# A change to a kernel

A Trainium2 kernel in Tile. Each change is traced through the code before it is run; then its result is given, and at the end why.

## The inputs

From the reference program:

~~~python
D_MODEL = 1024
BATCH = 1
SEQ = 1024
DEPTH = 2
N_EVEN = (DEPTH + 1) // 2
N_ODD = DEPTH // 2
QBLK = 128
EPS = 1e-6
MASK_VALUE = -1e30
A_WIDTH = D_MODEL // 2
A_HEAD_DIM = 64
A_HEADS = A_WIDTH // (2 * A_HEAD_DIM)
B_WIDTH = D_MODEL - A_WIDTH
POOL_WINDOWS = (2, 4, 8, 16)
B_GROUPS = len(POOL_WINDOWS)
B_GROUP_DIM = B_WIDTH // B_GROUPS
AB_IN = 3 * A_WIDTH + B_WIDTH
C_HEAD_DIM = 64
C_Q_HEADS = D_MODEL // C_HEAD_DIM
C_KV_HEADS = 2
C_GROUP = C_Q_HEADS // C_KV_HEADS
C_WINDOW = 128
C_IN = (C_Q_HEADS + 2 * C_KV_HEADS) * C_HEAD_DIM
D_FF = 2816
CONV_W = 3
kernel_name = "hybrid_diffattn_pool_swa_sink_convffn"
_drawn_inputs = setup_inputs
def setup_inputs(seed: int = 0) -> dict:
    key = jax.random.key(seed)
    ks = jax.random.split(key, 24)
    f32 = jnp.float32
    nrm = lambda k, shape, s: jax.random.normal(k, shape, f32) * s
    return {
        "x": nrm(ks[0], (BATCH, SEQ, D_MODEL), 1.0),
        "ab_norm": 1.0 + nrm(ks[1], (N_EVEN, D_MODEL), 0.02),
        "ab_w_in": nrm(ks[2], (N_EVEN, D_MODEL, AB_IN), D_MODEL ** -0.5),
        "a_q_norm": 1.0 + nrm(ks[3], (N_EVEN, A_HEAD_DIM), 0.02),
        "a_k_norm": 1.0 + nrm(ks[4], (N_EVEN, A_HEAD_DIM), 0.02),
        "a_lambda": nrm(ks[5], (N_EVEN, 4, A_HEAD_DIM), 0.1),
        "a_sub_norm": 1.0 + nrm(ks[6], (N_EVEN, 2 * A_HEAD_DIM), 0.02),
        "b_w_group": nrm(ks[7], (N_EVEN, B_GROUPS, B_GROUP_DIM, B_GROUP_DIM), B_GROUP_DIM ** -0.5),
        "b_scale": 1.0 + nrm(ks[8], (N_EVEN, B_WIDTH), 0.1),
        "ab_w_out": nrm(ks[9], (N_EVEN, A_WIDTH + B_WIDTH, D_MODEL), (A_WIDTH + B_WIDTH) ** -0.5),
        "c_norm": 1.0 + nrm(ks[10], (N_ODD, D_MODEL), 0.02),
        "c_w_in": nrm(ks[11], (N_ODD, D_MODEL, C_IN), D_MODEL ** -0.5),
        "c_q_norm": 1.0 + nrm(ks[12], (N_ODD, C_HEAD_DIM), 0.02),
        "c_k_norm": 1.0 + nrm(ks[13], (N_ODD, C_HEAD_DIM), 0.02),
        "c_sinks": nrm(ks[14], (N_ODD, C_Q_HEADS), 0.5),
        "c_w_out": nrm(ks[15], (N_ODD, C_Q_HEADS * C_HEAD_DIM, D_MODEL), (C_Q_HEADS * C_HEAD_DIM) ** -0.5),
        "f_norm": 1.0 + nrm(ks[16], (DEPTH, D_MODEL), 0.02),
        "f_w_up": nrm(ks[17], (DEPTH, D_MODEL, 2 * D_FF), D_MODEL ** -0.5),
        "f_conv": nrm(ks[18], (DEPTH, CONV_W, 2 * D_FF), CONV_W ** -0.5),
        "f_conv_b": nrm(ks[19], (DEPTH, 2 * D_FF), 0.02),
        "f_w_down": nrm(ks[20], (DEPTH, D_FF, D_MODEL), D_FF ** -0.5),
    }
def setup_inputs(seed=0):
    import zlib
    import numpy as np
    out = dict(_drawn_inputs(seed))
    spreads = {}
    factors = {'a_q_norm': 5.07,
     'a_k_norm': 6.421,
     'a_sub_norm': 5.006,
     'c_norm': 8.0,
     'c_q_norm': 8.0,
     'c_k_norm': 8.0,
     'f_norm': 3.395,
     'f_conv_b': 3.419,
     'c_sinks': 64.0}
    for name, (base, spread) in spreads.items():
        noise = np.random.default_rng([zlib.crc32(name.encode()), seed]).standard_normal(out[name].shape)
        drawn = base * np.exp(spread * noise) if base else spread * noise
        out[name] = __import__('jax').numpy.asarray(drawn.astype(out[name].dtype))
    for name, factor in factors.items():
        out[name] = (out[name] * factor).astype(out[name].dtype)
    return out
~~~

## The kernel

This version passes the check below.

~~~python
import math
from contextlib import ExitStack
import numpy as np
import concourse.bacc as _bacc
import concourse.bass as bass
import concourse.tile as tile
from concourse import mybir
from concourse.bass_utils import run_bass_kernel_spmd as _run
from concourse._compat import with_exitstack
F32 = mybir.dt.float32
F32R = mybir.dt.float32r
I32 = mybir.dt.int32
AF = mybir.ActivationFunctionType
ALU = mybir.AluOpType
AX = mybir.AxisListType
P = 128
D = 1024
S = 1024
ND = D // P
NB = S // P
HALF = 512
NF = 22
EPS = 1e-6
BIG = 1e30
AH = 4
LAM_INIT = 0.8 - 0.6 * math.exp(-0.3 * 0)
WINDOWS = (2, 4, 8, 16)
NG = 4
PAR_NORM = 0
PAR_AQ, PAR_AK, PAR_SUB, PAR_CQ, PAR_CK = 32, 33, 34, 35, 36
PAR_BS = 37
PAR_SINK = 41
PAR_N = 57
class Trunk:
    def __init__(self, ctx, tc, I, out):
        self.tc, self.nc, self.I, self.out = tc, tc.nc, I, out
        mk = lambda name, bufs, **k: ctx.enter_context(tc.tile_pool(name=name, bufs=bufs, **k))
        self.pc = mk("const", 1)
        self.pa = mk("acts", 1)
        self.pw = mk("weights", 1)
        self.pt = mk("small", 4)
        self.ps = mk("psum", 1, space=bass.MemoryType.PSUM)
        self.pd = mk("spill", 1, space=bass.MemoryType.DRAM)
        self.n = 0
    BUFS = {"x": 8, "xg": 16, "g": 9, "t": 5, "wr": 2, "ws": 8}
    def big(self, tag, dt=F32, shape=(P, 1024)):
        self.n += 1
        return self.pa.tile(list(shape), dt, name=f"{tag}_{self.n}", tag=tag, bufs=self.BUFS[tag])
    def half(self, dt=F32, shape=(P, 512)):
        self.n += 1
        return self.pa.tile(list(shape), dt, name=f"hf_{self.n}", tag="hf", bufs=4)
    def small(self, cols, tag, dt=F32, bufs=2):
        self.n += 1
        return self.pt.tile([P, cols], dt, name=f"{tag}_{self.n}", tag=tag, bufs=bufs)
    BANKS = {"s": 3, "q": 3, "d": 2}
    def bank(self, tag="q"):
        self.n += 1
        return self.ps.tile([P, 512], F32, name=f"ps{tag}_{self.n}", tag="ps" + tag, bufs=self.BANKS[tag])
    def mm3(self, out, pairs):
        k = 0
        n = 3 * len(pairs)
        for (ah, al), (bh, bl) in pairs:
            for a, b in ((ah, bh), (ah, bl), (al, bh)):
                self.nc.tensor.matmul(out, a, b, start=(k == 0), stop=(k == n - 1))
                k += 1
    def urgent(self):
        return self.tc.high_priority(offset=4000)
    def split(self, raw, hi, lo, eng=None):
        nc = self.nc
        nc.scalar.activation(hi, raw, AF.Copy)
        (eng or nc.vector).tensor_tensor(out=lo, in0=raw, in1=hi.bitcast(F32), op=ALU.subtract)
    def weave(self, main, side, rate):
        credit = 0.0
        for cost in main:
            credit += cost * rate
            while credit > 0:
                step = next(side, None)
                if step is None:
                    break
                credit -= step
    @staticmethod
    def drain(gen):
        for _ in gen:
            pass
    def load_split(self, src, tag="ws", shape=(P, 1024)):
        nc = self.nc
        raw = self.big("wr", F32, shape)
        nc.sync.dma_start(raw[:], src)
        hi = self.big(tag, F32R, shape)
        lo = self.big(tag, F32R, shape)
        with self.urgent():
            self.split(raw[:], hi[:], lo[:], nc.gpsimd)
        return hi, lo
    def rsqrt(self, out, z, cols):
        nc = self.nc
        seed = self.small(cols, "seed", I32, bufs=1)
        nc.vector.tensor_scalar(seed[:], z.bitcast(I32), -0.5, float(0x5F3759DF), ALU.mult, ALU.add)
        zh = self.small(cols, "zh", bufs=1)
        nc.vector.tensor_scalar(zh[:], z, -0.5, None, ALU.mult)
        y = seed[:].bitcast(F32)
        for it in range(3):
            t = self.small(cols, "nt", bufs=1)
            nc.vector.tensor_tensor(out=t[:], in0=y, in1=y, op=ALU.mult)
            nc.vector.tensor_tensor(out=t[:], in0=t[:], in1=zh[:], op=ALU.mult)
            if it < 2:
                yn = self.small(cols, "ny")
                dst = yn[:]
            else:
                dst = out
            nc.vector.scalar_tensor_tensor(
                out=dst, in0=t[:], scalar=1.5, in1=y, op0=ALU.add, op1=ALU.mult)
            y = dst
    def setup(self):
        nc, I = self.nc, self.I
        c = lambda name, cols, dt=F32: self.pc.tile([P, cols], dt, name=name, tag=name)
        self.par = c("par", PAR_N)
        nc.sync.dma_start(self.par[:], I["params"])
        self.idn = c("idn", P)
        nc.sync.dma_start(self.idn[:], I["ident"])
        self.cnt = c("cnt", 16)
        nc.sync.dma_start(self.cnt[:], I["counts"])
        nc.vector.reciprocal(self.cnt[:], self.cnt[:])
        self.gq = c("gq", 2)
        nc.vector.tensor_scalar(self.gq[:, 0:1], self.par[:, PAR_AQ:PAR_AQ + 1], -0.125, None, ALU.mult)
        nc.vector.tensor_scalar(self.gq[:, 1:2], self.par[:, PAR_CQ:PAR_CQ + 1], -0.125, None, ALU.mult)
        self.subg = c("subg", 1)
        nc.vector.tensor_scalar(
            self.subg[:], self.par[:, PAR_SUB:PAR_SUB + 1], 1.0 - LAM_INIT, None, ALU.mult)
        self.nsink = c("nsink", 16)
        nc.vector.tensor_scalar(
            self.nsink[:], self.par[:, PAR_SINK:PAR_SINK + 16], -1.0, None, ALU.mult)
        lam = self.half()
        nc.sync.dma_start(lam[:, :256], I["lam"])
        lp = lam[:, :256].rearrange("p (a b d) -> p a b d", a=2, b=2)
        pv = lam[:, 256:384].rearrange("p (a d) -> p a d", a=2)
        nc.vector.tensor_tensor(out=pv, in0=lp[:, :, 0, :], in1=lp[:, :, 1, :], op=ALU.mult)
        ls = c("lamsum", 2)
        nc.vector.tensor_reduce(ls[:], pv, axis=AX.X, op=ALU.add)
        le = c("lamexp", 2)
        nc.scalar.activation(le[:], ls[:], AF.Exp)
        self.neglam = c("neglam", 1)
        nc.vector.scalar_tensor_tensor(
            out=self.neglam[:], in0=le[:, 1:2], scalar=LAM_INIT, in1=le[:, 0:1],
            op0=ALU.subtract, op1=ALU.subtract)
    def norm_begin(self, idx):
        self.nidx = idx
        self.nxg = [(self.big("xg", F32R), self.big("xg", F32R)) for _ in range(ND)]
        self.nacc = [None, None]
        self.nr = self.small(NB, "r", bufs=2)
        self.nrbc = self.big("rbc")
    BUFS["rbc"] = 1
    def norm_feed(self, d, h, x):
        nc = self.nc
        sl = slice(h * HALF, (h + 1) * HALF)
        g = self.par[:, PAR_NORM + 8 * self.nidx + d:PAR_NORM + 8 * self.nidx + d + 1]
        hi, lo = self.nxg[d]
        nc.scalar.activation(hi[:, sl], x, AF.Copy, scale=g)
        nc.vector.scalar_tensor_tensor(
            out=lo[:, sl], in0=x, scalar=g, in1=hi[:, sl].bitcast(F32), op0=ALU.mult, op1=ALU.subtract)
        sq = self.half()
        nc.scalar.activation(sq[:], x, AF.Square)
        if d == 0:
            self.nacc[h] = sq
        else:
            acc = self.nacc[h]
            nc.gpsimd.tensor_tensor(out=acc[:], in0=acc[:], in1=sq[:], op=ALU.add)
    def norm_stats(self, h):
        nc = self.nc
        acc = self.nacc[h]
        pt = self.bank()
        for b in range(4):
            nc.tensor.transpose(pt[:, b * P:(b + 1) * P], acc[:, b * P:(b + 1) * P], self.idn[:])
        ms = self.small(4, "ms")
        nc.vector.tensor_reduce(ms[:], pt[:].rearrange("p (b f) -> p b f", b=4), axis=AX.X, op=ALU.add)
        z = self.small(4, "z")
        nc.vector.tensor_scalar(z[:], ms[:], 1.0 / D, EPS, ALU.mult, ALU.add)
        r = self.nr[:, 4 * h:4 * h + 4]
        self.rsqrt(r, z[:], 4)
        pb = self.bank()
        for b in range(4):
            nc.tensor.matmul(
                pb[:, b * P:(b + 1) * P],
                self.nr[:, 4 * h + b:4 * h + b + 1].to_broadcast([P, P]), self.idn[:],
                start=True, stop=True)
        nc.scalar.activation(self.nrbc[:, h * HALF:(h + 1) * HALF], pb[:], AF.Copy)
    def norm_done(self):
        return self.nxg, self.nr, self.nrbc
    def contract(self, ws, gs, x, after=None):
        nc = self.nc
        order = [(d, h) for d in range(ND) for h in range(2)]
        if after is not None:
            order = [(d, h) for h in range(2) for d in range(ND)]
        for d, h in order:
                yield 0.65 * len(ws)
                po = self.bank("dq"[d % 2])
                self.mm3(po[:], [((wh[:, d * P:(d + 1) * P], wl[:, d * P:(d + 1) * P]), g(h))
                                 for (wh, wl), g in zip(ws, gs)])
                xs = x[d][:, h * HALF:(h + 1) * HALF]
                with self.urgent():
                    nc.vector.tensor_tensor(out=xs, in0=po[:], in1=xs, op=ALU.add)
                if after is not None:
                    after(d, h, xs)
                    if d == ND - 1:
                        after(None, h, None)
    def ffn(self, layer, x, norm, after, begin=lambda: None):
        nc, I = self.nc, self.I
        xg, r, rbc = norm
        self.n += 1
        conv = self.pc.tile([P, 8 * NF], F32, name=f"conv_{self.n}", tag="conv", bufs=1)
        nc.sync.dma_start(conv[:], I["conv"][layer])
        def up_weights(i):
            return [self.load_split(I["w_up"][layer, 2 * i + k]) for k in range(2)]
        def convolve(ps, f):
            cw = lambda k: conv[:, 4 * f + k:4 * f + k + 1]
            hr = self.big("t")
            for h in range(2):
                sl = slice(h * HALF, (h + 1) * HALF)
                nc.vector.tensor_tensor(out=hr[:, sl], in0=ps[h][:], in1=rbc[:, sl], op=ALU.mult)
            c = self.big("t")
            nc.scalar.activation(c[:], hr[:], AF.Identity, bias=cw(3), scale=cw(2))
            nc.vector.scalar_tensor_tensor(
                out=c[:, 1:], in0=hr[:, :S - 1], scalar=cw(1), in1=c[:, 1:], op0=ALU.mult, op1=ALU.add)
            nc.vector.scalar_tensor_tensor(
                out=c[:, 2:], in0=hr[:, :S - 2], scalar=cw(0), in1=c[:, 2:], op0=ALU.mult, op1=ALU.add)
            return c
        def up(i, w):
            pss = [[None, None], [None, None]]
            order = [(0, 0), (1, 0), (0, 1), (1, 1)] if i == 0 else [(0, 0), (0, 1), (1, 0), (1, 1)]
            for k, h in order:
                wh, wl = w[k]
                sl = slice(h * HALF, (h + 1) * HALF)
                pss[k][h] = self.bank("s")
                self.mm3(pss[k][h][:], [((wh[:, d * P:(d + 1) * P], wl[:, d * P:(d + 1) * P]),
                                          (xg[d][0][:, sl], xg[d][1][:, sl])) for d in range(ND)])
            cg = convolve(pss[0], 2 * i)
            th = self.big("t")
            nc.scalar.activation(th[:], cg[:], AF.Tanh, scale=0.5)
            nc.vector.scalar_tensor_tensor(
                out=th[:], in0=th[:], scalar=1.0, in1=cg[:], op0=ALU.add, op1=ALU.mult)
            cu = convolve(pss[1], 2 * i + 1)
            nc.vector.scalar_tensor_tensor(
                out=cu[:], in0=th[:], scalar=0.5, in1=cu[:], op0=ALU.mult, op1=ALU.mult)
            gh, gl = self.big("g", F32R), self.big("g", F32R)
            self.split(cu[:], gh[:], gl[:])
            return gh, gl
        def acc(g):
            gh, gl = g
            return lambda h: (gh[:, h * HALF:(h + 1) * HALF], gl[:, h * HALF:(h + 1) * HALF])
        def down_weights(i):
            return [self.load_split(I["w_down"][layer, i + k]) for k in range(2)]
        steps = [("up", 0), ("up", 1)]
        for i in range(0, NF - 4, 2):
            steps += [("up", i + 2), ("down", i), ("up", i + 3)]
        steps += [("up", NF - 2), ("up", NF - 1), ("down", NF - 4), ("down", NF - 2)]
        load = {"up": up_weights, "down": down_weights}
        gs = {}
        w = load["up"](0)
        for n, (kind, i) in enumerate(steps):
            wn = load[steps[n + 1][0]](steps[n + 1][1]) if n + 1 < len(steps) else None
            if kind == "up":
                gs[i] = up(i, w)
            else:
                last = i == NF - 2
                if last:
                    begin()
                self.drain(self.contract(w, [acc(gs[i]), acc(gs[i + 1])], x, after if last else None))
            w = wn
    def in_weights(self, src):
        return [self.load_split(src[k], shape=(P, 4, 256)) for k in range(2)]
    def in_tokens(self, w, xg, b):
        po = self.bank("d")
        out = po[:, 0:256]
        n = 0
        for d in range(ND):
            wh, wl = w[d // 4]
            xh, xl = (t[:, b * P:(b + 1) * P] for t in xg[d])
            for a, m in ((xh, wh), (xh, wl), (xl, wh)):
                self.nc.tensor.matmul(out, a, m[:, d % 4, :], start=(n == 0), stop=(n == 23))
                n += 1
        return out, po[:, 256:]
    def head_stats(self, po, sq, ms, raw):
        nc = self.nc
        with self.urgent():
            nc.scalar.activation(raw, po, AF.Copy)
            nc.scalar.activation(sq, po, AF.Square)
            nc.vector.tensor_reduce(
                ms, sq.rearrange("p (g e) -> p g e", e=64), axis=AX.X, op=ALU.add)
    def head_norm(self, ms, r, k, raws, blocks):
        nc = self.nc
        cols = NB * k
        msv = ms[:].rearrange("p (b k) -> p b k", k=k)
        rb = r[:, :, None].to_broadcast([P, NB, k])
        z = self.small(cols, "hz", bufs=1)
        zv = z[:].rearrange("p (b k) -> p b k", k=k)
        nc.vector.tensor_tensor(out=zv, in0=msv, in1=rb, op=ALU.mult)
        nc.vector.tensor_tensor(out=zv, in0=zv, in1=rb, op=ALU.mult)
        nc.vector.tensor_scalar(z[:], z[:], 1.0 / 64, EPS, ALU.mult, ALU.add)
        R = self.small(cols, "hr", bufs=1)
        self.rsqrt(R[:], z[:], cols)
        Rv = R[:].rearrange("p (b k) -> p b k", k=k)
        nc.vector.tensor_tensor(out=Rv, in0=Rv, in1=rb, op=ALU.mult)
        for i, raw in enumerate(raws):
            v = raw[:].rearrange("p (b k e) -> p b k e", b=blocks, k=k)
            nc.vector.tensor_tensor(
                out=v, in0=v,
                in1=Rv[:, i * blocks:(i + 1) * blocks, :, None].to_broadcast([P, blocks, k, 64]),
                op=ALU.mult)
    def stack_q(self, get, gain, dsts):
        nc = self.nc
        for h in range(2):
            pt = self.bank()
            for b in range(4):
                nc.tensor.transpose(pt[:, b * P:(b + 1) * P], get(4 * h + b), self.idn[:])
            sl = slice(h * HALF, (h + 1) * HALF)
            for m, dst in enumerate(dsts):
                rows, other = slice(m * 64, (m + 1) * 64), slice((1 - m) * 64, (2 - m) * 64)
                nc.scalar.activation(dst[rows, sl], pt[rows, :], AF.Copy, scale=gain[rows, :])
                nc.vector.scalar_tensor_tensor(
                    out=dst[other, sl], in0=pt[rows, :], scalar=gain[rows, :], in1=dst[rows, sl].bitcast(F32),
                    op0=ALU.mult, op1=ALU.subtract)
    def stack_k(self, get, gain, his, lo):
        nc = self.nc
        for h in range(2):
            pt = self.bank()
            for b in range(4):
                nc.tensor.transpose(pt[:, b * P:(b + 1) * P], get(4 * h + b), self.idn[:])
            sl = slice(h * HALF, (h + 1) * HALF)
            for m, hi in enumerate(his):
                rows, other = slice(m * 64, (m + 1) * 64), slice((1 - m) * 64, (2 - m) * 64)
                nc.scalar.activation(hi[rows, sl], pt[rows, :], AF.Copy, scale=gain[rows, :])
                nc.scalar.activation(hi[other, sl], pt[rows, :], AF.Copy, scale=gain[rows, :])
                nc.vector.scalar_tensor_tensor(
                    out=lo[rows, sl], in0=pt[rows, :], scalar=gain[rows, :], in1=hi[rows, sl].bitcast(F32),
                    op0=ALU.mult, op1=ALU.subtract)
    def scores(self, out, m, q, k, qs, ks):
        nc = self.nc
        his, lo = k
        rows = slice(m * 64, (m + 1) * 64)
        nc.tensor.matmul(out, q[:, qs], his[m][:, ks], start=True, stop=False)
        nc.tensor.matmul(out, q[rows, qs], lo[rows, ks], start=False, stop=True)
    def project_qk(self, w, norm, raws):
        xg, r, _ = norm
        raws += [self.big("x"), self.big("x")]
        ms = self.small(NB * 4, "hms", bufs=2)
        for b in range(NB):
            po, sq = self.in_tokens(w, xg, b)
            self.head_stats(po, sq, ms[:, 4 * b:4 * b + 4],
                            raws[b // 4][:, (b % 4) * 256:(b % 4 + 1) * 256])
            if b == NB - 1:
                self.head_norm(ms, r, 4, raws, 4)
            yield 2.6
    def project_v(self, w, norm, raws):
        xg, r, _ = norm
        raws += [self.big("x"), self.big("x")]
        for b in range(NB):
            po, _ = self.in_tokens(w, xg, b)
            with self.urgent():
                self.nc.scalar.activation(
                    raws[b // 4][:, (b % 4) * 256:(b % 4 + 1) * 256], po, AF.Copy, scale=r[:, b:b + 1])
            yield 2.6
    def split_v(self, raws):
        vs = []
        for i in range(4):
            v = self.big("g", F32R, (P, 2, 2, 2, P))
            src = raws[i // 2][:, (i % 2) * 512:(i % 2 + 1) * 512].rearrange("p (b h e) -> p b h e", b=2, h=2)
            for b in range(2):
                hi, lo = v[:, b, :, 0, :], v[:, b, :, 1, :]
                self.split(src[:, b], hi, lo)
            vs.append(v)
        return vs
    def a_attend(self, h, raws, vs, o):
        nc, I = self.nc, self.I
        tab = self.big("t")
        nc.sync.dma_start(tab[:], I["tab_a"][h])
        q = [self.big("g", F32R) for _ in range(2)]
        k = ([self.big("g", F32R) for _ in range(2)], self.big("g", F32R))
        get = lambda o: (lambda b: raws[b // 4][:, (b % 4) * 256 + o:(b % 4) * 256 + o + P])
        self.stack_q(get(0), self.gq[:, 0:1], q)
        self.stack_k(get(P), self.par[:, PAR_AK:PAR_AK + 1], *k)
        yield 8.0
        ms = self.small(NB, "oms")
        r0 = self.small(NB, "r0")
        for j in range(NB):
            n = (j + 1) * P
            l = self.small(2, "l")
            ps = []
            for m in range(2):
                p = self.big("t")
                low = 3e38
                for c in range(0, n, HALF):
                    w = min(HALF, n - c)
                    e = max(w, 256)
                    s = self.bank("s")
                    self.scores(s[:, :e], m, q[m], k, slice(j * P, (j + 1) * P), slice(c, c + e))
                    mn = self.small(1, "mn")
                    nc.vector.tensor_tensor_reduce(
                        out=p[:, c:c + w], in0=s[:, :w], in1=tab[:, S - n + c:S - n + c + w],
                        scale=1.0, scalar=low, op0=ALU.add, op1=ALU.min, accum_out=mn[:])
                    low = mn[:]
                nc.scalar.activation(p[:, :n], p[:, :n], AF.Exp, bias=mn[:], scale=-1.0,
                                     accum_out=l[:, m:m + 1])
                ps.append(p)
                yield 0.3 + 0.14 * (j + 1)
            rl = self.small(2, "rl")
            nc.vector.reciprocal(rl[:], l[:])
            nc.vector.tensor_copy(r0[:, j:j + 1], rl[:, 0:1])
            al = self.small(1, "al")
            nc.vector.scalar_tensor_tensor(
                out=al[:], in0=l[:, 0:1], scalar=self.neglam[:], in1=rl[:, 1:2],
                op0=ALU.mult, op1=ALU.mult)
            at = ps[0]
            nc.vector.scalar_tensor_tensor(
                out=at[:, :n], in0=ps[1][:, :n], scalar=al[:], in1=at[:, :n], op0=ALU.mult, op1=ALU.add)
            po = self.bank()
            for c in range(0, n, HALF):
                w = min(HALF, n - c)
                pt = self.bank()
                for kb in range(w // P):
                    nc.tensor.transpose(
                        pt[:, kb * P:(kb + 1) * P], at[:, c + kb * P:c + (kb + 1) * P], self.idn[:])
                th, tl = self.half(F32R), self.half(F32R)
                self.split(pt[:, :w], th[:, :w], tl[:, :w])
                for kb in range(w // P):
                    b = c // P + kb
                    v = vs[b // 2][:, b % 2, h % 2].rearrange("p t e -> p (t e)")
                    for t, tt in enumerate((th, tl)):
                        nc.tensor.matmul(po[:, :256], tt[:, kb * P:(kb + 1) * P], v,
                                         start=(b == 0 and t == 0), stop=(b == j and t == 1))
            ob = o[:, j * P:(j + 1) * P]
            nc.vector.tensor_reduce(
                ob, po[:, :256].rearrange("p (t e) -> p e t", t=2), axis=AX.X, op=ALU.add)
            nc.scalar.activation(po[:, 256:384], ob, AF.Square, accum_out=ms[:, j:j + 1])
            yield 0.8 + 0.28 * (j + 1)
        z = self.small(NB, "oz")
        nc.vector.tensor_tensor(out=z[:], in0=ms[:], in1=r0[:], op=ALU.mult)
        nc.vector.tensor_tensor(out=z[:], in0=z[:], in1=r0[:], op=ALU.mult)
        nc.vector.tensor_scalar(z[:], z[:], 1.0 / P, EPS, ALU.mult, ALU.add)
        R = self.small(NB, "oR")
        self.rsqrt(R[:], z[:], NB)
        nc.vector.tensor_tensor(out=R[:], in0=R[:], in1=r0[:], op=ALU.mult)
        ov = o[:].rearrange("p (b e) -> p b e", b=NB)
        nc.vector.tensor_tensor(
            out=ov, in0=ov, in1=R[:, :, None].to_broadcast([P, NB, P]), op=ALU.mult)
        for c in range(2):
            pt = self.bank()
            for b in range(4):
                nc.tensor.transpose(pt[:, b * P:(b + 1) * P], ov[:, 4 * c + b, :], self.idn[:])
            nc.scalar.activation(o[:, c * HALF:(c + 1) * HALF], pt[:], AF.Copy, scale=self.subg[:])
        yield 3.0
    def a_pool(self, g, w, wg, norm, dst):
        nc = self.nc
        xg, _, rbc = norm
        wh, wl = w
        u = self.big("x")
        for h in range(2):
            sl = slice(h * HALF, (h + 1) * HALF)
            pu = self.bank("s")
            self.mm3(pu[:], [((wh[:, d * P:(d + 1) * P], wl[:, d * P:(d + 1) * P]),
                              (xg[d][0][:, sl], xg[d][1][:, sl])) for d in range(ND)])
            nc.vector.tensor_tensor(out=u[:, sl], in0=pu[:], in1=rbc[:, sl], op=ALU.mult)
        win = WINDOWS[g]
        s, step = u, 1
        while step < win:
            t = self.big("t")
            nc.vector.tensor_tensor(out=t[:, step:], in0=s[:, step:], in1=s[:, :S - step], op=ALU.add)
            nc.scalar.activation(t[:, :step], s[:, :step], AF.Copy)
            s, step = t, 2 * step
        nc.vector.tensor_tensor(
            out=s[:, :win - 1], in0=s[:, :win - 1], in1=self.cnt[:, :win - 1], op=ALU.mult)
        nc.vector.scalar_tensor_tensor(
            out=s[:, win - 1:], in0=s[:, win - 1:], scalar=1.0 / win, in1=u[:, win - 1:],
            op0=ALU.mult, op1=ALU.subtract)
        nc.vector.tensor_tensor(
            out=s[:, :win - 1], in0=s[:, :win - 1], in1=u[:, :win - 1], op=ALU.subtract)
        ph, pl = self.big("g", F32R), self.big("g", F32R)
        self.split(s[:], ph[:], pl[:])
        m = self.big("t")
        gh, gl = (t[:, g * P:(g + 1) * P] for t in wg)
        for h in range(2):
            sl = slice(h * HALF, (h + 1) * HALF)
            po = self.bank()
            self.mm3(po[:], [((gh, gl), (ph[:, sl], pl[:, sl]))])
            nc.scalar.activation(m[:, sl], po[:], AF.Copy, scale=self.par[:, PAR_BS + g:PAR_BS + g + 1])
        nc.sync.dma_start(dst, m[:])
    def load_x(self, src):
        x = [self.big("x") for _ in range(ND)]
        for h in range(2):
            for d in range(ND):
                sl = slice(h * HALF, (h + 1) * HALF)
                self.nc.sync.dma_start(x[d][:, sl], src[d * P:(d + 1) * P, sl])
        return x
    def halves(self, t):
        hi, lo = t
        return lambda h: (hi[:, h * HALF:(h + 1) * HALF], lo[:, h * HALF:(h + 1) * HALF])
    def split_mix(self, m, tag):
        hi, lo = self.big(tag, F32R), self.big(tag, F32R)
        self.split(m[:], hi[:], lo[:], self.nc.gpsimd)
        return hi, lo
    def layer_a(self, w, norm, bd, after):
        I = self.I
        nc = self.nc
        raw = self.half()
        nc.sync.dma_start(raw[:], I["w_group"])
        wg = (self.half(F32R), self.half(F32R))
        self.split(raw[:], wg[0][:], wg[1][:])
        for g in range(4):
            wn = self.load_split(I["a_u"][g + 1]) if g < 3 else self.in_weights(I["a_qk"][0])
            self.a_pool(g, w, wg, norm, bd[g * P:(g + 1) * P, :])
            w = wn
        qk = [[] for _ in range(AH)]
        va, vb = [], []
        wv = self.in_weights(I["a_v"][0])
        self.drain(self.project_qk(w, norm, qk[0]))
        w = self.in_weights(I["a_qk"][1])
        self.drain(self.project_v(wv, norm, va))
        def dense():
            wn = self.in_weights(I["a_v"][1])
            yield from self.project_qk(w, norm, qk[1])
            w2 = self.in_weights(I["a_qk"][2])
            yield from self.project_v(wn, norm, vb)
            w3 = self.in_weights(I["a_qk"][3])
            yield from self.project_qk(w2, norm, qk[2])
            yield from self.project_qk(w3, norm, qk[3])
        side = dense()
        mixes = []
        vs = self.split_v(va)
        for h in range(AH - 1):
            mixes.append(self.big("x"))
            if h == 2:
                vs = self.split_v(vb)
            self.weave(self.a_attend(h, qk[h], vs, mixes[h]), side, (0.95, 0.95, 0.8)[h])
        self.drain(side)
        def project_out():
            am = [self.split_mix(mixes[i], "xg") for i in range(2)]
            m2.append(self.split_mix(mixes[2], "xg"))
            x.extend(self.load_x(I["xT"]))
            yield from self.contract([self.load_split(I["a_out"][i]) for i in range(2)],
                                     [self.halves(m) for m in am], x)
            for k in (4, 6):
                ws = [self.load_split(I["a_out"][k + i]) for i in range(2)]
                bm = []
                for i in range(2):
                    raw = self.big("wr")
                    nc.sync.dma_start(raw[:], bd[(k - 4 + i) * P:(k - 3 + i) * P, :])
                    bm.append(self.split_mix(raw, "xg"))
                yield from self.contract(ws, [self.halves(m) for m in bm], x)
        x, m2 = [], []
        side = project_out()
        o3 = self.big("rbc")
        self.weave(self.a_attend(3, qk[3], vs, o3), side, 1.3)
        m3 = self.split_mix(o3, "g")
        ws = [self.load_split(I["a_out"][2 + i]) for i in range(2)]
        self.drain(side)
        self.norm_begin(1)
        self.drain(self.contract(ws, [self.halves(m) for m in (m2[0], m3)], x, after))
        return x
    def c_project_kv(self, w, norm):
        nc = self.nc
        xg, r, _ = norm
        raw = self.big("x")
        ms = self.small(NB * 2, "hms", bufs=2)
        vh, vl = self.big("g", F32R), self.big("g", F32R)
        for b in range(NB):
            po, sq = self.in_tokens(w, xg, b)
            sl = slice(b * P, (b + 1) * P)
            self.head_stats(po[:, :P], sq[:, :P], ms[:, 2 * b:2 * b + 2], raw[:, sl])
            nc.scalar.activation(vh[:, sl], po[:, P:], AF.Copy, scale=r[:, b:b + 1])
            nc.vector.scalar_tensor_tensor(
                out=vl[:, sl], in0=po[:, P:], scalar=r[:, b:b + 1], in1=vh[:, sl].bitcast(F32),
                op0=ALU.mult, op1=ALU.subtract)
        self.head_norm(ms, r, 2, [raw], NB)
        k = ([self.big("g", F32R) for _ in range(2)], self.big("g", F32R))
        self.stack_k(lambda b: raw[:, b * P:(b + 1) * P], self.par[:, PAR_CK:PAR_CK + 1], *k)
        return k, (vh, vl)
    def c_attend(self, g, raws, k, v, o):
        nc, I = self.nc, self.I
        tab = self.big("t")
        nc.sync.dma_start(tab[:], I["tab_c"][g])
        tabv = tab[:].rearrange("p (i c) -> p i c", i=4)
        q = [self.big("g", F32R) for _ in range(4)]
        for t in range(2):
            get = lambda b: raws[b // 4][:, (b % 4) * 256 + t * P:(b % 4) * 256 + (t + 1) * P]
            self.stack_q(get, self.gq[:, 1:2], (q[t], q[2 + t]))
        yield 5.0
        for j in range(NB):
            p = self.big("t")
            sv = [self.bank("s") for _ in range(2)]
            pv = p[:].rearrange("p (i c) -> p i c", i=4)
            c0 = 0 if j == 0 else (j - 1) * P
            w = P if j == 0 else 2 * P
            mn = self.small(4, "cmn")
            l = self.small(4, "cl")
            for i in range(4):
                self.scores(sv[i // 2][:, (i % 2) * 256:(i % 2 + 1) * 256], i // 2, q[i], k,
                            slice(j * P, (j + 1) * P), slice(c0, c0 + 256))
                nc.vector.tensor_tensor_reduce(
                    out=pv[:, i, :w], in0=sv[i // 2][:, (i % 2) * 256:(i % 2) * 256 + w], in1=tabv[:, i, 256 - w:], scale=1.0,
                    scalar=self.nsink[:, 4 * g + i:4 * g + i + 1], op0=ALU.add, op1=ALU.min,
                    accum_out=mn[:, i:i + 1])
                nc.scalar.activation(pv[:, i, :w], pv[:, i, :w], AF.Exp, bias=mn[:, i:i + 1],
                                     scale=-1.0, accum_out=l[:, i:i + 1])
            es = self.small(4, "es")
            nc.vector.tensor_tensor(
                out=es[:], in0=mn[:], in1=self.par[:, PAR_SINK + 4 * g:PAR_SINK + 4 * g + 4], op=ALU.add)
            nc.scalar.activation(es[:], es[:], AF.Exp)
            nc.vector.tensor_tensor(out=l[:], in0=l[:], in1=es[:], op=ALU.add)
            rl = self.small(4, "crl")
            nc.vector.reciprocal(rl[:], l[:])
            nc.vector.tensor_tensor(
                out=pv[:, :, :w], in0=pv[:, :, :w],
                in1=rl[:, :, None].to_broadcast([P, 4, w]), op=ALU.mult)
            po = self.bank()
            nk = w // P
            for kv in range(2):
                pt = self.bank()
                for kb in range(nk):
                    for t in range(2):
                        nc.tensor.transpose(
                            pt[:, (2 * kb + t) * P:(2 * kb + t + 1) * P],
                            pv[:, 2 * kv + t, kb * P:(kb + 1) * P], self.idn[:])
                th, tl = self.half(F32R), self.half(F32R)
                self.split(pt[:, :2 * w], th[:, :2 * w], tl[:, :2 * w])
                sl = lambda kb: slice((c0 // P + kb) * P, (c0 // P + kb + 1) * P)
                ts = lambda kb: slice(kb * 256, (kb + 1) * 256)
                self.mm3(po[:, kv * 256:(kv + 1) * 256],
                         [((v[0][:, sl(kb)], v[1][:, sl(kb)]), (th[:, ts(kb)], tl[:, ts(kb)]))
                          for kb in range(nk)])
            oc = slice((j % 4) * P, (j % 4 + 1) * P)
            for kv in range(2):
                rows = slice(64 * kv, 64 * kv + 64)
                nc.scalar.activation(
                    o[j // 4][rows, :, oc],
                    po[rows, kv * 256:(kv + 1) * 256].rearrange("p (t q) -> p t q", t=2), AF.Copy)
            yield 4.0
    def layer_c(self, norm, xd, after):
        I = self.I
        k, v = self.c_project_kv(self.in_weights(I["c_kv"]), norm)
        qs = [[] for _ in range(NG)]
        w0 = self.in_weights(I["c_q"][0])
        self.drain(self.project_qk(w0, norm, qs[0]))
        def dense():
            for g in range(1, NG):
                yield from self.project_qk(self.in_weights(I["c_q"][g]), norm, qs[g])
        shape = (P, 2, HALF)
        def split_o(o, tag):
            hs = []
            for h in range(2):
                hi, lo = self.big(tag, F32R, shape), self.big(tag, F32R, shape)
                self.split(o[h][:], hi[:], lo[:], self.nc.gpsimd)
                hs.append((hi, lo))
            return [(lambda h, t=t: (hs[h][0][:, t, :], hs[h][1][:, t, :])) for t in range(2)]
        side = dense()
        os = []
        for g in range(NG - 1):
            os.append([self.big("x", F32, shape) for _ in range(2)])
            self.weave(self.c_attend(g, qs[g], k, v, os[g]), side, 0.6)
        self.drain(side)
        x, sp = [], []
        def project_out():
            sp.extend(split_o(os[g], "xg") for g in range(NG - 1))
            x.extend(self.load_x(xd))
            for g in range(NG - 1):
                ws = [self.load_split(I["c_out"][2 * g + t]) for t in range(2)]
                yield from self.contract(ws, sp[g], x)
        side = project_out()
        o3 = [self.big("rbc", F32, shape), self.big("t", F32, shape)]
        self.weave(self.c_attend(3, qs[3], k, v, o3), side, 1.5)
        g3 = split_o(o3, "g")
        ws = [self.load_split(I["c_out"][6 + t]) for t in range(2)]
        self.drain(side)
        self.norm_begin(3)
        self.drain(self.contract(ws, g3, x, after))
        return x
    def feed(self, spill=None):
        def after(d, h, xs):
            if d is None:
                self.norm_stats(h)
            else:
                self.norm_feed(d, h, xs)
                if spill is not None:
                    self.nc.sync.dma_start(spill[d * P:(d + 1) * P, h * HALF:(h + 1) * HALF], xs)
        return after
    def run(self):
        w = self.load_split(self.I["a_u"][0])
        self.setup()
        xd = self.pd.tile([D, S], F32, name="xd", tag="xd")
        x = self.load_x(self.I["xT"])
        self.norm_begin(0)
        f = self.feed()
        for h in range(2):
            for d in range(ND):
                f(d, h, x[d][:, h * HALF:(h + 1) * HALF])
            f(None, h, None)
        bd = self.pd.tile([512, S], F32, name="bd", tag="bd")
        x = self.layer_a(w, self.norm_done(), bd, self.feed())
        norm = self.norm_done()
        self.ffn(0, x, norm, self.feed(xd), lambda: self.norm_begin(2))
        x = self.layer_c(self.norm_done(), xd, self.feed())
        norm = self.norm_done()
        def store(d, h, xs):
            if d is not None:
                self.nc.sync.dma_start(
                    self.out[d * P:(d + 1) * P, h * HALF:(h + 1) * HALF], xs)
        self.ffn(1, x, norm, store)
@with_exitstack
def trunk_kernel(ctx: ExitStack, tc: tile.TileContext, I, out):
    Trunk(ctx, tc, I, out).run()
def _constants():
    p = np.arange(P, dtype=np.float64)[:, None]
    tab_a = np.zeros((AH, P, S), np.float32)
    rel = p + (S - P) - np.arange(S)[None, :]
    for h in range(AH):
        slope = 2.0 ** (-8.0 * (h + 1) / AH)
        tab_a[h] = np.where(rel >= 0, slope * rel, BIG)
    rel = P + p - np.arange(2 * P)[None, :]
    valid = (rel >= 0) & (rel < P)
    tab_c = np.zeros((NG, P, 4, 2 * P), np.float32)
    for g in range(NG):
        for i in range(4):
            hd = 8 * (i // 2) + 2 * g + i % 2
            slope = np.float32(2.0 ** (-8.0 * (hd + 1) / 16))
            tab_c[g, :, i] = np.where(valid, slope * rel.astype(np.float32), np.float32(BIG))
    counts = np.tile(np.arange(1, 17, dtype=np.float32)[None], (P, 1))
    return tab_a, tab_c.reshape(NG, P, 1024), counts, np.eye(P, dtype=np.float32)
def kernel(x, ab_norm, ab_w_in, a_q_norm, a_k_norm, a_lambda, a_sub_norm, b_w_group, b_scale,
           ab_w_out, c_norm, c_w_in, c_q_norm, c_k_norm, c_sinks, c_w_out,
           f_norm, f_w_up, f_conv, f_conv_b, f_w_down):
    A = lambda a: np.asarray(a)
    C = np.ascontiguousarray
    x, ab_w_in, c_w_in = A(x), A(ab_w_in), A(c_w_in)
    f_w_up, f_w_down, f_conv, f_conv_b = A(f_w_up), A(f_w_down), A(f_conv), A(f_conv_b)
    cols = lambda v: A(v).reshape(-1, P).T
    twice = lambda v: np.concatenate([A(v).reshape(64, 1)] * 2, axis=0)
    heads = [8 * (i // 2) + 2 * g + i % 2 for g in range(NG) for i in range(4)]
    row = lambda v: np.broadcast_to(A(v).reshape(1, -1), (P, A(v).size))
    params = np.concatenate([
        cols(ab_norm), cols(A(f_norm)[0]), cols(c_norm), cols(A(f_norm)[1]),
        twice(a_q_norm), twice(a_k_norm), cols(a_sub_norm), twice(c_q_norm), twice(c_k_norm),
        cols(b_scale), row(A(c_sinks)[0][heads])], axis=1)
    def chunks(w, n):
        return w.reshape(ND, P, -1, n).transpose(2, 1, 0, 3)
    wa = ab_w_in[0]
    qk = np.concatenate([wa[:, :512].reshape(D, 4, 1, P), wa[:, 512:1024].reshape(D, 4, 1, P)], axis=2)
    a_qk = chunks(qk.reshape(D, 1024), 256).reshape(4, P, 2, 1024).transpose(0, 2, 1, 3)
    a_v = chunks(wa[:, 1024:1536], 256).reshape(2, P, 2, 1024).transpose(0, 2, 1, 3)
    a_u = chunks(wa[:, 1536:], P).reshape(4, P, 1024)
    wc = c_w_in[0]
    order = [hd for g in range(NG) for hd in (2 * g, 8 + 2 * g, 2 * g + 1, 9 + 2 * g)]
    cq = wc[:, :1024].reshape(D, 16, 64)[:, order].reshape(D, 1024)
    c_q = chunks(cq, 256).reshape(4, P, 2, 1024).transpose(0, 2, 1, 3)
    c_kv = chunks(wc[:, 1024:], 256).reshape(P, 2, 1024).transpose(1, 0, 2)
    c_out = A(c_w_out)[0].reshape(16, 64, D)[order].reshape(ND, P, D)
    w_up = np.stack([
        chunks(np.stack([f_w_up[l][:, :NF * P].reshape(D, NF, P),
                         f_w_up[l][:, NF * P:].reshape(D, NF, P)], axis=2).reshape(D, 2 * NF * P), P)
        .reshape(2 * NF, P, 1024) for l in range(2)])
    cw = np.concatenate([f_conv, f_conv_b[:, None, :]], axis=1)
    conv = cw.reshape(2, 4, 2, NF, P).transpose(0, 4, 3, 2, 1).reshape(2, P, NF * 2 * 4)
    tab_a, tab_c, counts, ident = _constants()
    ins = {
        "xT": x[0].T, "params": params, "lam": row(a_lambda), "ident": ident, "counts": counts,
        "tab_a": tab_a, "tab_c": tab_c, "conv": conv,
        "a_qk": a_qk, "a_v": a_v, "a_u": a_u,
        "w_group": A(b_w_group)[0].transpose(1, 0, 2).reshape(P, 512),
        "a_out": A(ab_w_out)[0].reshape(ND, P, D),
        "c_q": c_q, "c_kv": c_kv, "c_out": c_out,
        "w_up": w_up, "w_down": f_w_down.reshape(2, NF, P, D),
    }
    ins = {k: C(v) for k, v in ins.items()}
    nc = _bacc.Bacc("TRN2", target_bir_lowering=False, num_devices=1)
    aps, arrays = {}, []
    for i, (k, v) in enumerate(ins.items()):
        aps[k] = nc.dram_tensor(f"in_{i}_dram", v.shape, mybir.dt.from_np(v.dtype), kind="ExternalInput").ap()
    out = nc.dram_tensor("out_0_dram", (D, S), F32, kind="ExternalOutput").ap()
    with tile.TileContext(nc, schedule_with_timeline_sim=True) as tc:
        trunk_kernel(tc, aps, out)
    nc.finalize()
    r = _run(nc, [{f"in_{i}_dram": v for i, v in enumerate(ins.values())}], core_ids=[0])
    return C(r.results[0]["out_0_dram"].T)[None]
~~~

## The check

Each version is built for the chip and then run in the instruction-level simulator with its race detector on. The run must end, and the outputs must be finite and agree with the reference within bounds. A version can fail by a data race, a semaphore race, a deadlock, NaN or inf, wrong values, a read of memory that it has not written, or a refusal by the build. The simulator fills memory that was never written with NaN and refuses most reads of bytes that still belong to an earlier tile. Tile gives a tile its slot at its first write; tiles of one tag take their slots in the order in which the code first writes them, while other ready work may be reordered; a deadlock over slots is found when the kernel is built.

## Change 1, to the kernel above

~~~diff
--- before.py
+++ after.py
@@ -1,5 +1,6 @@
 import math
 from contextlib import ExitStack
+from itertools import islice
 import numpy as np
 import concourse.bacc as _bacc
 import concourse.bass as bass
@@ -26,6 +27,10 @@
 LAM_INIT = 0.8 - 0.6 * math.exp(-0.3 * 0)
 WINDOWS = (2, 4, 8, 16)
 NG = 4
+RATES_A = (0.75, 0.75, 0.7, 1.2)
+RATES_C = (0.6, 0.6, 0.65, 1.2)
+SPLIT_A = 20
+SPLIT_C = 7
 PAR_NORM = 0
 PAR_AQ, PAR_AK, PAR_SUB, PAR_CQ, PAR_CK = 32, 33, 34, 35, 36
 PAR_BS = 37
@@ -63,8 +68,8 @@
             for a, b in ((ah, bh), (ah, bl), (al, bh)):
                 self.nc.tensor.matmul(out, a, b, start=(k == 0), stop=(k == n - 1))
                 k += 1
-    def urgent(self):
-        return self.tc.high_priority(offset=4000)
+    def urgent(self, offset=4000):
+        return self.tc.high_priority(offset=offset)
     def split(self, raw, hi, lo, eng=None):
         nc = self.nc
         nc.scalar.activation(hi, raw, AF.Copy)
@@ -185,14 +190,14 @@
         nc.scalar.activation(self.nrbc[:, h * HALF:(h + 1) * HALF], pb[:], AF.Copy)
     def norm_done(self):
         return self.nxg, self.nr, self.nrbc
-    def contract(self, ws, gs, x, after=None):
+    def contract(self, ws, gs, x, after=None, banks="dq"):
         nc = self.nc
         order = [(d, h) for d in range(ND) for h in range(2)]
         if after is not None:
             order = [(d, h) for h in range(2) for d in range(ND)]
         for d, h in order:
                 yield 0.65 * len(ws)
-                po = self.bank("dq"[d % 2])
+                po = self.bank(banks[d % len(banks)])
                 self.mm3(po[:], [((wh[:, d * P:(d + 1) * P], wl[:, d * P:(d + 1) * P]), g(h))
                                  for (wh, wl), g in zip(ws, gs)])
                 xs = x[d][:, h * HALF:(h + 1) * HALF]
@@ -521,38 +526,41 @@
             w3 = self.in_weights(I["a_qk"][3])
             yield from self.project_qk(w2, norm, qk[2])
             yield from self.project_qk(w3, norm, qk[3])
-        side = dense()
+        x, am = [], {}
+        def project_out():
+            for i in range(2):
+                am[i] = self.split_mix(mixes[i], "xg")
+            x.extend(self.load_x(I["xT"]))
+            for k in (4, 6, 0):
+                ws = [self.load_split(I["a_out"][k + i]) for i in range(2)]
+                ms = []
+                for i in range(2):
+                    if k == 0:
+                        ms.append(am[i])
+                        continue
+                    raw = self.big("wr")
+                    nc.sync.dma_start(raw[:], bd[(k - 4 + i) * P:(k - 3 + i) * P, :])
+                    ms.append(self.split_mix(raw, "xg"))
+                yield from self.contract(ws, [self.halves(m) for m in ms], x, banks="d")
+        side, out_side = dense(), project_out()
         mixes = []
         vs = self.split_v(va)
-        for h in range(AH - 1):
-            mixes.append(self.big("x"))
+        for h in range(AH):
+            mixes.append(self.big("x" if h < AH - 1 else "rbc"))
             if h == 2:
                 vs = self.split_v(vb)
-            self.weave(self.a_attend(h, qk[h], vs, mixes[h]), side, (0.95, 0.95, 0.8)[h])
-        self.drain(side)
-        def project_out():
-            am = [self.split_mix(mixes[i], "xg") for i in range(2)]
-            m2.append(self.split_mix(mixes[2], "xg"))
-            x.extend(self.load_x(I["xT"]))
-            yield from self.contract([self.load_split(I["a_out"][i]) for i in range(2)],
-                                     [self.halves(m) for m in am], x)
-            for k in (4, 6):
-                ws = [self.load_split(I["a_out"][k + i]) for i in range(2)]
-                bm = []
-                for i in range(2):
-                    raw = self.big("wr")
-                    nc.sync.dma_start(raw[:], bd[(k - 4 + i) * P:(k - 3 + i) * P, :])
-                    bm.append(self.split_mix(raw, "xg"))
-                yield from self.contract(ws, [self.halves(m) for m in bm], x)
-        x, m2 = [], []
-        side = project_out()
-        o3 = self.big("rbc")
-        self.weave(self.a_attend(3, qk[3], vs, o3), side, 1.3)
-        m3 = self.split_mix(o3, "g")
+            main = self.a_attend(h, qk[h], vs, mixes[h])
+            self.weave(islice(main, SPLIT_A if h == 2 else None), side, RATES_A[h])
+            if h == 2:
+                self.drain(side)
+                side = out_side
+                self.weave(main, side, RATES_A[3])
+                am[2] = self.split_mix(mixes[2], "xg")
+        am[3] = self.split_mix(mixes[3], "g")
         ws = [self.load_split(I["a_out"][2 + i]) for i in range(2)]
         self.drain(side)
         self.norm_begin(1)
-        self.drain(self.contract(ws, [self.halves(m) for m in (m2[0], m3)], x, after))
+        self.drain(self.contract(ws, [self.halves(am[i]) for i in (2, 3)], x, after))
         return x
     def c_project_kv(self, w, norm):
         nc = self.nc
@@ -649,23 +657,26 @@
                 self.split(o[h][:], hi[:], lo[:], self.nc.gpsimd)
                 hs.append((hi, lo))
             return [(lambda h, t=t: (hs[h][0][:, t, :], hs[h][1][:, t, :])) for t in range(2)]
-        side = dense()
-        os = []
-        for g in range(NG - 1):
-            os.append([self.big("x", F32, shape) for _ in range(2)])
-            self.weave(self.c_attend(g, qs[g], k, v, os[g]), side, 0.6)
-        self.drain(side)
-        x, sp = [], []
+        x, os, sp = [], [], []
         def project_out():
-            sp.extend(split_o(os[g], "xg") for g in range(NG - 1))
+            for g in range(NG - 2):
+                sp.append(split_o(os[g], "xg"))
             x.extend(self.load_x(xd))
             for g in range(NG - 1):
                 ws = [self.load_split(I["c_out"][2 * g + t]) for t in range(2)]
-                yield from self.contract(ws, sp[g], x)
-        side = project_out()
-        o3 = [self.big("rbc", F32, shape), self.big("t", F32, shape)]
-        self.weave(self.c_attend(3, qs[3], k, v, o3), side, 1.5)
-        g3 = split_o(o3, "g")
+                yield from self.contract(ws, sp[g], x, banks="d")
+        side = dense()
+        for g in range(NG):
+            last = g == NG - 1
+            os.append([self.big("rbc" if last else "x", F32, shape), self.big("t" if last else "x", F32, shape)])
+            main = self.c_attend(g, qs[g], k, v, os[g])
+            self.weave(islice(main, SPLIT_C if g == NG - 2 else None), side, RATES_C[g])
+            if g == NG - 2:
+                self.drain(side)
+                side = project_out()
+                self.weave(main, side, RATES_C[3])
+                sp.append(split_o(os[g], "xg"))
+        g3 = split_o(os[NG - 1], "g")
         ws = [self.load_split(I["c_out"][6 + t]) for t in range(2)]
         self.drain(side)
         self.norm_begin(3)
@@ -673,10 +684,12 @@
         return x
     def feed(self, spill=None):
         def after(d, h, xs):
-            if d is None:
-                self.norm_stats(h)
-            else:
-                self.norm_feed(d, h, xs)
+            with self.urgent(8000):
+                if d is None:
+                    self.norm_stats(h)
+                else:
+                    self.norm_feed(d, h, xs)
+            if d is not None:
                 if spill is not None:
                     self.nc.sync.dma_start(spill[d * P:(d + 1) * P, h * HALF:(h + 1) * HALF], xs)
         return after
~~~

### Trace

1. The diff, hunk by hunk.
- Import of `islice`; constants `RATES_A`, `RATES_C`, `SPLIT_A = 20`, `SPLIT_C = 7`: trace-time only.
- `urgent(offset)`: priority parameter.
- `contract(..., banks)`: chooses the PSUM tag, `psd` (2 banks) or `psq` (3); default `"dq"` as before.
- `layer_a`: `project_out` starts inside head 2, order k = 4, 6, 0, tag `psd` only. Touches `x` (8 slots), `xg` (16), `ws` (8), `wr` (2), `g` (9), `rbc` (1), lists `qk`, `vb`, `am`, `mixes`.
- `layer_c`: the same inside group 2. Touches the same tags, `t` (5), lists `qs`, `os`, `sp`.
- `feed`: `norm_stats` and `norm_feed` under `urgent(8000)`; spill DMA outside it.

2. Are `qk[h]` and `vb` traced before they are read at the lower rates? `a_attend` yields 8.0, then per j 1.4 + 0.56(j+1) in three yields, then 3.0: 8 + 31.36 + 3 = 42.36. At 0.75 the credit is 31.77, and 31.77 / 2.6 = 12.2, so 13 side steps per head. `qk[1]` with its `head_norm` is complete at step 8, `vb` at 16, `qk[2]` at 24. Head 1 starts after 13 steps, head 2 and `split_v(vb)` after 26. `qk[3]` is finished by `self.drain(side)` at `h == 2`. All four are written first.

3. Where does `SPLIT_A` cut? Yield 1 is the stacking, yields 2 to 19 are j = 0..5, yield 20 is j = 6, m = 0. `islice` stops after 20 items and `main` resumes in the second `weave`. `mixes[2]` was first written at j = 0, so it takes its `x` slot before `load_x` in tag order. `mixes[0]` and `mixes[1]` are complete when `split_mix` reads them.

4. Tag `x` before the cut. End of head 1: `mixes[0]`, `mixes[1]`, `vb` (2), `qk[2]` (2), the first tile of `qk[3]` (step 25): 7 of 8. `vb` is freed by `split_v`, which takes four `g` slots; `qk[2]` by stacking into the other five (4 + 2 + 3 = 9). Room remains for `mixes[2]` and the second tile of `qk[3]`.

5. Tag `x` at the cut: can `load_x` lock up? After `am[0]`, `am[1]` are split, three slots stay held: `mixes[2]` and `qk[3]` (2). `x[0..4]` get slots, `x[5..7]` are held back. The releases:
- `mixes[2]`: needs j = 6, 7 (tags `pss`, `psq`, `t`, `hf`) and `am[2] = self.split_mix(mixes[2], "xg")`.
- `qk[3]`: needs `stack_q`/`stack_k` of head 3, with `psq` banks and the five `g` slots that head 2 frees after its j = 7 scores.

Neither chain first writes an `x` or `psd` tile. `am[2]` follows the four k = 4 `xg` tiles in tag order. Those come from `wr` loads traced behind the held `x[5..7]` loads; they carry another tag and are ready work, which may be reordered. The chain stays open.

6. How far does the side run in the rest of head 2? Costs 1.28 + 2.76 + 1.42 + 1.42 + 3.04 + 3.0 = 12.92, times 1.2 = 15.5, at 1.3 each: 12 calls. The yield precedes the work, so 11 steps are traced, (0,0) to (5,0). The add `in0=po[:], in1=xs` for (5,0) keeps one `psd` bank until `x[5]` lands. The only other user of that tag, `in_tokens`, was drained. `banks="d"` keeps a stalled contraction out of `psq`, which the releases of step 5 need.

7. Tags `xg` and `ws` in layer A. The 16 norm tiles are free once `dense` is drained. Order: `am[0]`, `am[1]` (4), k = 4 (4), `am[2]` (2), k = 6 (4): 14 of 16. `ws`: k = 4 and k = 6 fill 8; k = 0 takes the slots of k = 4 once the matmuls of (7,1) have read them. Head 3 gives 50.8 of credit; 36 yields remain (46.8), so the generator ends inside the weave. The final four `ws` tiles take the slots of k = 6.

8. The last contraction of layer A. `norm_begin(1)` asks for 16 `xg` tiles while `am[2]` holds 2, so `nxg[7]` is held until the matmuls of (7,1). Those read `ws`, `am[2]`, `am[3]` and take `psd`/`psq` banks. `norm_stats(0)` precedes them in `psq` order and depends on `sq` and `acc`, not on `hi`/`lo`; its `nrbc` write gets the `rbc` slot after `split_mix(mixes[3], "g")`. No cycle forms.

9. Values in layer A. k = 0 pairs `a_out[0], a_out[1]` with `am[0], am[1]`; k = 4 reads `bd` rows 0..255 with `a_out[4..5]`; k = 6 rows 256..511 with `a_out[6..7]`; the tail pairs `a_out[2..3]` with `am[2], am[3]`. All eight chunks enter once; only the order of fp32 adds into `x` changes. Each `po` is a fresh bank tile with `start=(k == 0)` and a single group.

10. Layer C pacing. `c_attend` costs 5 + 8·4 = 37; at 0.6 that is 22.2 / 2.6, 9 steps. `qs[1]` needs 8 (has 9), `qs[2]` needs 16 (has 18), `qs[3]` is drained at g = 2. `SPLIT_C = 7` covers the stacking and j = 0..5. `o[j // 4]` first writes `os[2][1]` at j = 4, ahead of `load_x` in tag order. This matters: behind `x[7]` it could never get a slot.

11. Tag `x` in layer C. At the cut `os[0..2]` (6) and `qs[3]` (2) fill 8. `split_o` of `os[0]`, `os[1]` into 8 `xg` tiles frees four for `x[0..3]`. `x[4..7]` follow the split of `os[2]` (`xg` then 12 of 16) and the `stack_q` of group 3 (`g`: 3 + 2 + 4 = 9, the four `q` slots free after j = 7 of group 2). Neither needs `x` or `psd`.

12. Is `sp[2]` there in time? The remaining credit is 2·4·1.2 = 9.6, 8 calls, all inside the contraction of g = 0. `sp[0]`, `sp[1]` are appended at the first call and `sp.append(split_o(os[g], "xg"))` right after the weave. `sp[2]` is read at call 33. Group 3 adds 35 calls (44.4 / 1.3), 43 of 49; `drain` does the rest. The final `ws` tiles are traced during the g = 2 contraction and take the slots of g = 1, already finished. `os[3]` uses `rbc` and `t`, with `tab` and `p` beside it: 3 of 5.

13. `feed`. The same instructions on the same engines; only priority changes, and Tile derives the semaphores from tile accesses. The spill still runs for each `d is not None`, so `xd` is fully written before `load_x(xd)`. No tag, size or `bufs` value grows, and no new operand kind appears.

14. Weighing. No certain fault was found. The riskiest new access is `x.extend(self.load_x(...))` traced while three (layer A) or four (layer C) `x` slots are still held. It is closed by `banks="d"`, by `self.drain(side)` before the switch, and by the cuts falling after the first writes of `mixes[2]` and `os[2][1]`. The residual risk is a slot deadlock at build time if the `wr` loads of step 5 were not moved ahead of the held loads. The version should build, run to the end and match the reference.

Verdict before the run: it passes the check (chance of passing: 85 in 100).

### Result

The version passed the check.

## Why change 1 passed

A near version deadlocked:

~~~text
DeadlockException: Deadlock detected!
Tile conv_2532_13809 (needed by I-13810, InstDMACopy from kernel.py::212) is waiting for a slot of tag 'conv' of pool 'const' (bufs=1); all of that tag's slots are held by conv_1063_4909.
Tile x_600_3211 (needed by I-3219, InstDMACopy from kernel.py::492) is waiting for a slot of tag 'x' of pool 'acts' (bufs=8); all of that tag's slots are held by x_484_2644, x_485_2645, x_594_3205, x_595_3206, x_596_3207, x_597_3208, x_598_3209, x_599_3210.
Tile wr_985_4607 (needed by I-4608, InstDMACopy from kernel.py::90) is waiting for a slot of tag 'wr' of pool 'acts' (bufs=2); all of that tag's slots are held by wr_816_4024, wr_819_4030.
[cut]
~~~

From that version to this one (the hunks that bear on the fault; 4 others are left out):

~~~diff
--- before.py
+++ after.py
@@ -27,6 +28,8 @@
 WINDOWS = (2, 4, 8, 16)
 NG = 4
-RATES_A = (0.95, 0.95, 0.95, 1.2)
-RATES_C = (0.65, 0.65, 0.65, 1.2)
+RATES_A = (0.75, 0.75, 0.7, 1.2)
+RATES_C = (0.6, 0.6, 0.65, 1.2)
+SPLIT_A = 20
+SPLIT_C = 7
 PAR_NORM = 0
 PAR_AQ, PAR_AK, PAR_SUB, PAR_CQ, PAR_CK = 32, 33, 34, 35, 36
@@ -539,9 +542,6 @@
                     nc.sync.dma_start(raw[:], bd[(k - 4 + i) * P:(k - 3 + i) * P, :])
                     ms.append(self.split_mix(raw, "xg"))
-                yield from self.contract(ws, [self.halves(m) for m in ms], x)
-        def chain(*gens):
-            for gen in gens:
-                yield from gen()
-        side = chain(dense, project_out)
+                yield from self.contract(ws, [self.halves(m) for m in ms], x, banks="d")
+        side, out_side = dense(), project_out()
         mixes = []
         vs = self.split_v(va)
@@ -550,6 +550,10 @@
             if h == 2:
                 vs = self.split_v(vb)
-            self.weave(self.a_attend(h, qk[h], vs, mixes[h]), side, RATES_A[h])
+            main = self.a_attend(h, qk[h], vs, mixes[h])
+            self.weave(islice(main, SPLIT_A if h == 2 else None), side, RATES_A[h])
             if h == 2:
+                self.drain(side)
+                side = out_side
+                self.weave(main, side, RATES_A[3])
                 am[2] = self.split_mix(mixes[2], "xg")
         am[3] = self.split_mix(mixes[3], "g")
~~~

The tight spot is `x.extend(self.load_x(I["xT"]))`: eight tiles of tag `x`, which has 8 slots, kept past the last contraction, which needs `am[2]` and hence `mixes[2]`. The deciding rule is Tile's, stated with the check and on no skill page: a slot is given at the first write, and tiles of one tag are first written in code order. So `mixes[2]` must be written before these loads are traced. `islice(main, SPLIT_A if h == 2 else None)` and `side = out_side` ensure it: `project_out` starts after yield 20 of head 2, while `mixes[2]` is first written at j = 0.

The near version used `chain(dense, project_out)` at rate 0.95: 42.36 × 0.95 / 2.6 = 15.5, so 16 steps per head, and the 32 steps of `dense` end with head 1. The first yield of head 2, before j = 0, starts `project_out`, so `mixes[2]` queues behind `x[7]` as a ninth tile. The message fits: `x_594` to `x_599` hold six slots, `x_484` and `x_485` (likely `qk[3]`) two, and `x_600` (likely `x[6]`) waits. The `wr` and `conv` lines are likely consequences. That deadlock is found at build, so no program exists. `banks="d"` alone: not run. The pass settles nothing about the chip.

The trace in hindsight. Step 3 decided it: `mixes[2]` "takes its `x` slot before `load_x` in tag order"; step 10 gave the reason for layer C. The counts hold on recount (42.36, 13, 12, 14 of 16, 9, 8, 33, 43 of 49).

Step 6, "The only other user of that tag, `in_tokens`", is false: `contract` with default `"dq"` also takes `psd`, in the layer tails and `ffn`; those tiles come later in tag order.

Step 5 rested on Tile moving the `wr` loads past the held `x[5..7]` loads; the pass settles that doubt of step 14 for this build. Step 14 counts `banks="d"` among the closing lines; its need alone is not run. Steps 2, 10 and 14 credit `self.drain(side)` at the cut with finishing `qk[3]` and `qs[3]`, but it traces nothing there: 6 steps of `dense` remain (15.6), and the credit before the cut is 29.44 × 0.7 = 20.6 in layer A and 29 × 0.65 = 18.85 in layer C, so `dense` ends inside the first `weave`.

To carry over. When a change starts a woven side generator earlier, compute from the rates the yield at which it first writes tiles of a shared tag. Check that any tile of that tag which its long-lived tiles depend on is first written before them, within `bufs`.
